# A change to a kernel

A Trainium2 kernel in Tile. Each change is traced through the code before it is run; then its result is given, and at the end why.

## The inputs

From the reference program:

~~~python
D_MODEL = 1024
BATCH = 1
SEQ = 2048
DEPTH = 1
D_CONV = 1024
CONV_WIDTH = 31
RWKV_HEAD = 64
RWKV_HEADS = D_MODEL // RWKV_HEAD
D_RWKV = RWKV_HEADS * RWKV_HEAD
DECAY_LORA = 64
AAA_LORA = 64
TS_WIDTH = 3 * D_RWKV + DECAY_LORA + AAA_LORA
SPLITS = (D_CONV, 2 * D_CONV, 3 * D_CONV, 3 * D_CONV + TS_WIDTH, 3 * D_CONV + TS_WIDTH + D_RWKV, 3 * D_CONV + TS_WIDTH + D_RWKV + D_MODEL)
D_IN = 3 * D_CONV + TS_WIDTH + D_RWKV + 2 * D_MODEL
RWKV_SPLITS = (D_RWKV, 2 * D_RWKV, 3 * D_RWKV, 3 * D_RWKV + DECAY_LORA)
RMS_EPS = 1e-6
LN_EPS = 1e-5
GN_EPS = 64e-5
L2_EPS = 1e-12
kernel_name = 'hybrid_conformer_conv_rwkv7_adaln'
_drawn_inputs = setup_inputs
def setup_inputs(seed: int = 0) -> dict:
    key = jax.random.key(seed)
    ks = jax.random.split(key, 24)
    f32 = jnp.float32
    nrm = lambda k, shape, s: jax.random.normal(k, shape, f32) * s
    L = DEPTH
    return {
        'x': nrm(ks[0], (BATCH, SEQ, D_MODEL), 1.0),
        'c': nrm(ks[1], (BATCH, D_MODEL), 1.0),
        'ada_w': nrm(ks[2], (L, D_MODEL, 3 * D_MODEL), 0.5 * D_MODEL ** -0.5),
        'ada_b': nrm(ks[3], (L, 3 * D_MODEL), 0.01),
        'norm_g': 1.0 + nrm(ks[4], (L, D_MODEL), 0.1),
        'w_in': nrm(ks[5], (L, D_MODEL, D_IN), D_MODEL ** -0.5),
        'conv_k': nrm(ks[6], (L, CONV_WIDTH, D_CONV), CONV_WIDTH ** -0.5),
        'conv_b': nrm(ks[7], (L, D_CONV), 0.01),
        'conv_ln_g': 1.0 + nrm(ks[8], (L, D_CONV), 0.1),
        'conv_ln_b': nrm(ks[9], (L, D_CONV), 0.01),
        'w_conv_out': nrm(ks[10], (L, D_CONV, D_MODEL), D_CONV ** -0.5),
        'rwkv_mu': jax.random.uniform(ks[11], (L, TS_WIDTH), f32, 0.0, 1.0),
        'rwkv_w0': jax.random.uniform(ks[12], (L, D_RWKV), f32, -6.0, -1.0),
        'rwkv_w2': nrm(ks[13], (L, DECAY_LORA, D_RWKV), 0.1 * DECAY_LORA ** -0.5),
        'rwkv_a0': nrm(ks[14], (L, D_RWKV), 0.1),
        'rwkv_a2': nrm(ks[15], (L, AAA_LORA, D_RWKV), 0.5 * AAA_LORA ** -0.5),
        'rwkv_k_k': 0.85 + nrm(ks[16], (L, D_RWKV), 0.05),
        'rwkv_k_a': 1.0 + nrm(ks[17], (L, D_RWKV), 0.05),
        'rwkv_r_k': nrm(ks[18], (L, RWKV_HEADS, RWKV_HEAD), 0.1),
        'rwkv_gn_g': 1.0 + nrm(ks[19], (L, D_RWKV), 0.1),
        'rwkv_gn_b': nrm(ks[20], (L, D_RWKV), 0.01),
        'w_rwkv_out': nrm(ks[21], (L, D_RWKV, D_MODEL), D_RWKV ** -0.5),
        'w_out': nrm(ks[22], (L, D_MODEL, D_MODEL), D_MODEL ** -0.5),
        'final_g': 1.0 + nrm(ks[23], (D_MODEL,), 0.1),
    }
def setup_inputs(seed=0):
    import zlib
    import numpy as np
    out = dict(_drawn_inputs(seed))
    spreads = {}
    factors = {'ada_b': 8.0,
     'conv_b': 8.0,
     'conv_ln_g': 7.354,
     'conv_ln_b': 64.0,
     'rwkv_w2': 8.0,
     'rwkv_a0': 8.0,
     'rwkv_k_k': 5.188,
     'rwkv_k_a': 5.671,
     'rwkv_gn_g': 5.049,
     'rwkv_gn_b': 64.0}
    for name, (base, spread) in spreads.items():
        noise = np.random.default_rng([zlib.crc32(name.encode()), seed]).standard_normal(out[name].shape)
        drawn = base * np.exp(spread * noise) if base else spread * noise
        out[name] = __import__('jax').numpy.asarray(drawn.astype(out[name].dtype))
    for name, factor in factors.items():
        out[name] = (out[name] * factor).astype(out[name].dtype)
    return out
~~~

## The kernel

This version passes the check below. Parts that the changes do not touch are left out, as marked.

~~~python
import math
from contextlib import ExitStack
import concourse.bass as bass
import concourse.tile as tile
from concourse import mybir
from concourse.masks import make_identity
from concourse._compat import with_exitstack
F32 = mybir.dt.float32
F32R = mybir.dt.float32r
I32 = mybir.dt.int32
AF = mybir.ActivationFunctionType
ALU = mybir.AluOpType
AX = mybir.AxisListType
PSUM = bass.MemoryType.PSUM
# ... lines 15 to 20 left out
CH = 64
NCH = TB // CH
# ... lines 23 to 62 left out
LCH, LNORM, LXN, LLOW = 3.4, 30.0, 12.0, 8.0
# ... lines 64 to 78 left out
def hybrid_block(ctx: ExitStack, tc: tile.TileContext, x, vecs, convk, w2a2, final_g, ada, w_in, w_co, w_ro, w_o, crow, out,
# ... lines 80 to 121 left out
    clock, bank, done, grp, blk = [0.0], [0.0], set(), {}, {}
    def te(us):
        clock[0] += us
        return nc.tensor
# ... lines 126 to 129 left out
    class Thread:
        def __init__(self, gen, rank, hp):
            self.gen, self.rank, self.hp, self.cond, self.delay, self.since = gen, rank, hp, None, 0.0, clock[0]
            threads.append(self)
        def ready(self):
            if self.since is None:
                if not self.cond():
                    return False
                self.since = clock[0]
            return clock[0] >= self.since + self.delay
        def resume(self):
# ... lines 141 to 146 left out
            self.since = clock[0] if self.cond is None else None
    def pick(jobs):
        for n, j_ in enumerate(jobs[:look[0]]):
# ... lines 150 to 155 left out
    def compose(jobs):
        while jobs or threads:
# ... lines 158 to 165 left out
            if j_ is None:
                clock[0] += 0.25
# ... lines 168 to 200 left out
    def ogate(n, half):
        back = kept.setdefault(("o", n), [dp.tile([P, KT, P], F32R, name=f"k{p_}_o{n[0]}_{n[1]}", tag=f"k{p_}_o{n[0]}_{n[1]}")
                                          for p_ in "hl"])
        hs = slice(half * 4, half * 4 + 4)
        st, gr, hi = hx("w_st"), hx("w_gr"), hx("w_hi")
        behind(nc.sync.dma_start(st.rearrange("p (k n) -> p k n", k=4), wsrc["o"][n][:, hs, :]))
# ... lines 207 to 211 left out
        behind(nc.scalar.copy(hi.bitcast(F32R), st))
# ... lines 213 to 215 left out
        for d_, s_ in zip(back, (hi, st)):
            behind(nc.sync.dma_start(d_[:, hs, :].bitcast(F32), s_.rearrange("p (k n) -> p k n", k=4)))
    pending = [(name, n) for name in ("ro", "co") for n in range(KT)]
    def keep(name, n, half):
        back = kept.setdefault((name, n), [dp.tile([P, KT, P], F32R, name=f"k{p_}_{name}{n}", tag=f"k{p_}_{name}{n}")
                                           for p_ in "hl"])
        hs = slice(half * 4, half * 4 + 4)
        st, hi = hx("w_st"), hx("w_hi")
        behind(nc.sync.dma_start(st.rearrange("p (k n) -> p k n", k=4), wsrc[name][n][:, hs, :]))
        yield LLD
        behind(nc.scalar.copy(hi.bitcast(F32R), st))
# ... lines 227 to 229 left out
        for d_, s_ in zip(back, (hi, st)):
            behind(nc.sync.dma_start(d_[:, hs, :].bitcast(F32), s_.rearrange("p (k n) -> p k n", k=4)))
    ada_ld, front_ld = [None], []
    def load_w(name, n, hl=None, held=None):
# ... lines 234 to 244 left out
        with tc.high_priority(HP):
            nc.scalar.copy(hi, st)
# ... lines 247 to 259 left out
    def mm3k(ps, w, a, k):
# ... lines 261 to 263 left out
        for t, (ww, aa) in enumerate(((whi, ahi), (whi, alo), (wlo, ahi))):
            for q in range(ms):
                qs = slice(q * NS, q * NS + NS)
                lastpe[0] = te(0.113 * 2 / ms).matmul(ps[:, qs], ww[:, k, :], aa[k][:, qs], start=(k == 0 and t == 0 and q == 0),
                                 stop=(k == KT - 1 and t == 2 and q == ms - 1), skip_group_check=ms > 1).ins
# ... lines 269 to 275 left out
    def ada_cols(srow, pool, tag, bufs, pairs):
        for n, (rows, dsts) in enumerate(pairs):
# ... lines 278 to 290 left out
    def xload0():
        xs = []
        for i in range(NTT // 2):
            xt = l3.tile([P, 2, D], F32, name="x0", tag="uv", bufs=2)
# ... lines 295 to 302 left out
    l3 = late.enter_context(tc.tile_pool(name="l3", bufs=3))
    lt = late.enter_context(tc.tile_pool(name="lt", bufs=2))
# ... lines 305 to 311 left out
    pa = late.enter_context(tc.tile_pool(name="pa", bufs=PAB, space=PSUM))
# ... lines 313 to 374 left out
    def xnorm(b, tts, wait):
        yield wait
        for tt in tts:
# ... lines 378 to 393 left out
            for kh in range(2):
# ... lines 395 to 399 left out
                for i in range(4):
                    te(0.108).transpose(pt[:, i, :], xh[kh][:, i * P:(i + 1) * P], ident)
                bank[0] = clock[0] + 3.6
# ... lines 403 to 412 left out
    def hsplit(h, k, src):
        hi = hp.tile([P, TB], F32R, name="h_hi", tag="h_hi", bufs=HB)
        lo = hp.tile([P, TB], F32R, name="h_lo", tag="h_lo", bufs=HB)
        with tc.high_priority(HP):
            nc.scalar.copy(hi, src)
# ... lines 418 to 436 left out
    def hprep0(xs, ada_steps):
# ... lines 438 to 452 left out
        for k in range(KT):
# ... lines 454 to 459 left out
            for tt in range(NTT):
                nc.tensor.matmul(pt[:, tt, :], xs[tt][:, k * P:(k + 1) * P], dg[:, tt, :], start=(tt == 0),
                                 stop=(tt == NTT - 1), skip_group_check=True)
# ... lines 463 to 465 left out
            for i, ti in enumerate(tiles_):
# ... lines 467 to 476 left out
            for i, ti in enumerate(tiles_):
# ... lines 478 to 504 left out
    def prow(e):
        return slice(64, 128) if e == 0 else slice(0, 64)
    def vrow(e):
        return slice(0, 64) if e == 0 else slice(64, 128)
    kcol, rcol = prow, vrow
    def pair(b, G, q_, pr, uv, Asb, rn, res, flags):
# ... lines 511 to 519 left out
        behind(nc.scalar.copy(wl, wf))
        for i in range(2):
            sl = slice(64 * i, 64 * i + 64)
# ... lines 523 to 525 left out
        te(0.227).matmul(pw, wl[:, 0, :], lora[0], start=True, stop=False)
        te(0.227).matmul(pw, wlo[:, 0, :], lora[0], start=False, stop=True)
        M = e1.tile([P, TB], F32, name="M", tag="M")
        nc.scalar.activation(M, pw, AF.Tanh, scale=0.5, bias=w0h[:, pr:pr + 1])
        pq = pa.tile([P, TB], F32, name="aux", tag="aux")
        te(0.227).matmul(pq, wl[:, 1, :], lora[1], start=True, stop=False)
        te(0.227).matmul(pq, wlo[:, 1, :], lora[1], start=False, stop=True)
        ta = e1.tile([P, TB], F32, name="ta", tag="ta", bufs=1)
        nc.scalar.activation(ta, pq, AF.Tanh, scale=0.5, bias=a0h[:, pr:pr + 1])
        nc.scalar.activation(M, M, AF.Identity, scale=1.0, bias=1.0)
        for half in range(2):
            cs = slice(half * TB // 2, (half + 1) * TB // 2)
            nc.vector.tensor_tensor_scan(out=M[:, cs], data0=keepm, data1=M[:, cs], initial=0.0, op0=ALU.mult, op1=ALU.add)
        E1 = e1.tile([P, NCH, CH + 1], F32, name="E1", tag="E1", bufs=1)
# ... lines 540 to 543 left out
        pe = l3.tile([P, NCH], F32, name="pe", tag="pe", bufs=4)
# ... lines 545 to 547 left out
        KR = l3.tile([P, NCH // 2, 4 * CH], F32, name="KR", tag="KR", bufs=KRB)
        BK = l3.tile([P, NCH // 2, 4 * CH], F32, name="BK", tag="BK", bufs=BKB)
# ... lines 550 to 571 left out
        pss = pa.tile([P, NCH // 2, 2], F32, name="aux", tag="aux")
        for c in range(NCH):
            te(0.078).matmul(pss[prow(c % 2), c // 2, :], sq[:, c * CH:c * CH + CH], hones, start=True, stop=True,
               skip_group_check=True)
# ... lines 576 to 587 left out
        for c4 in range(NCH // 4):
            if c4:
                yield LA2
            pA = [pa.tile([P, 2, 256], F32, name="aux", tag="aux") for _ in range(2)]
            for c in range(4):
                for hh in range(2):
                    cc, e = (c4 * 4 + c) // 2, c % 2
                    es = slice(e * 128, e * 128 + 128)
                    hs = slice(64 * hh, 64 * hh + 64)
                    te(0.166).matmul(pA[hh][:, c // 2, es], BK[hs, cc, es], KR[hs, cc, es],
                       start=(c == 0), stop=(c == 3), skip_group_check=True)
            for hh in range(2):
                nc.vector.tensor_tensor(
                    out=Asb[:, hh, c4 * 4:c4 * 4 + 4, :].rearrange("p (a e) n -> p a (e n)", e=2),
                    in0=pA[hh], in1=flat(maskA).unsqueeze(1).broadcast_to([P, 2, 256]), op=ALU.mult)
        for e in range(2):
            sl = prow(e)
            tri = Asb[sl, :, e::2, kcol(e)]
            ENT[TRE].tensor_tensor(out=tri, in0=tri, in1=rq[sl].rearrange("p c h -> p h c").unsqueeze(3).broadcast_to(
                [64, 2, NCH // 2, CH]), op=ALU.mult)
        flags.add(("A", q_))
        BKe = BK.rearrange("p a (e n) -> p (a e) n", e=2)
        nc.gpsimd.tensor_tensor(out=BKe, in0=BKe, in1=pe.unsqueeze(2).broadcast_to([P, NCH, 2 * CH]), op=ALU.mult)
# ... lines 611 to 616 left out
        nc.scalar.copy(rh, rk)
        lo = e1.tile([P, TB], F32R, name="s_lo", tag="sq")
        nc.gpsimd.tensor_tensor(out=lo, in0=rk, in1=rh.bitcast(F32), op=ALU.subtract)
        yield (lambda: G < 2 or ("norm", G - 2) in done, LVV)
        pv = pa.tile([P, 4, P], F32, name="aux", tag="aux")
        for tt in range(NTT):
            te(0.108).transpose(pv[:, tt, :], vv[:, tt * P:(tt + 1) * P], ident)
        for e in range(2):
            nc.scalar.copy(uv[vrow(e), e::2, q_, :], pv[vrow(e)])
        pb = pa.tile([P, TB], F32, name="aux", tag="aux")
        te(0.227).matmul(pb, bones, rh, start=True, stop=False)
        te(0.227).matmul(pb, bones, lo, start=False, stop=True)
        nc.scalar.copy(rk, pb)
        nc.gpsimd.tensor_tensor(out=vv, in0=rk, in1=vv, op=ALU.mult)
        flags.add(("B", q_))
        yield LST
        behind(nc.sync.dma_start(bv_dram[b][pr], vv))
        tk = l3.tile([P, NCH, P], F32, name="tk", tag="tk", bufs=TKB)
        yield (lambda: not q_ or G < 1 or ("chain", G - 1) in done, LTK)
        for c4 in range(NCH // 4):
            if c4:
                yield LTK
            pt = pa.tile([P, 4, P], F32, name="aux", tag="aux")
            for c in range(4):
                cc, e = (c4 * 4 + c) // 2, c % 2
                te(0.108).transpose(pt[:, c, :], BK[:, cc, e * 128:e * 128 + 128], ident)
            nc.scalar.copy(tk[:, c4 * 4:c4 * 4 + 4, :], pt)
        res.update(KR=KR, tk=tk, pe=pe)
        flags.add(("T", q_))
        done.add(("pair", G, q_))
    inv, full = {}, {}
    def inverse(G):
        As, rn, uv, R = grp[G]
        dA = dp.tile([2, 2, NCH // 2, 2, 2, 32, 32], F32, name="dA", tag="dA", bufs=2)
        dT = dp.tile([32, 2, 2, NCH // 2, 2, 2, 32], F32, name="dT", tag="dT", bufs=2)
        At = full[G]
        yield LDA
        for e in range(2):
            for bk in range(2):
                sl = slice(64 - 64 * e + 32 * bk, 96 - 64 * e + 32 * bk)
                behind(nc.sync.dma_start(dA[:, :, :, e, bk].rearrange("q h c s t -> s (q h) c t"),
                                         At[sl, :, :, e::2, sl].rearrange("p q h c t -> p (q h) c t")))
        yield LLA
        La = lt.tile([P, 32, 32], F32, name="La", tag="La", bufs=1)
        dAl = dA.rearrange("q h c e k s t -> (q h c e k) s t")
        for half in range(2):
            behind(nc.sync.dma_start(La[64 * half:64 * half + 64], dAl))
        yield LLD
        TT = lt.tile([P, 16, 32], F32, name="TT", tag="TT", bufs=1)
        TTf = TT.rearrange("p a b -> p (a b)")
        nc.gpsimd.memset(TT, 0.0)
        nc.gpsimd.memset(TTf[0:64, 0::34], 1.0)
        nc.gpsimd.memset(TTf[64:128, 1::34], 1.0)
        tmp = lt.tile([P, 16, 32], F32, name="itmp", tag="i2")
        for j in range(31):
            ni, nt = j // 2 + 1, 31 - j
            first = nc.gpsimd.tensor_tensor(out=tmp[:, :ni, :nt], in0=La[:, j:j + 1, j + 1:].broadcast_to([P, ni, nt]),
                                            in1=TT[:, :ni, j:j + 1].broadcast_to([P, ni, nt]), op=ALU.mult)
            if j == 0:
                behind(first)
            nc.gpsimd.tensor_tensor(out=TT[:, :ni, j + 1:], in0=TT[:, :ni, j + 1:], in1=tmp[:, :ni, :nt],
                                    op=ALU.add)
        yield LPO
        dTl = dT.rearrange("(i w) q h c e k t -> w (q h c e k) i t", w=2)
        for half in range(2):
            behind(nc.sync.dma_start(dTl[half], TT[64 * half:64 * half + 64]))
        yield LDT
        for e in range(2):
            for bk in range(2):
                sl = slice(64 - 64 * e + 32 * bk, 96 - 64 * e + 32 * bk)
                behind(nc.sync.dma_start(At[sl, :, :, e::2, sl].rearrange("p q h c t -> p (q h) c t"),
                                         dT[:, :, :, :, e, bk, :].rearrange("s q h c t -> s (q h) c t")))
        yield LAS
        T11 = lt.tile([P, 2, 2, NCH // 2, 32], F32, name="T11", tag="i2")
        for e in range(2):
            lo_, hi_ = quarters(e)
            for q in range(2):
                for hh in range(2):
                    behind(nc.vector.transpose(T11[lo_, q, hh], As[q][lo_, hh, e::2, lo_]))
        yield LT1
        inv[G] = T11
    def quarters(e):
# ... lines 699 to 705 stand in the diff
        return clock[0] >= bank[0]
    def last(G, a, b):
        return a
    def merge(G):
        yield (lambda: G in inv, 0.0)
        As, rn, uv, R = grp[G]
        T11 = inv[G]
# ... lines 713 to 737 stand in the diff
        lch = last(G, LCH, 2.8)
        yield (lambda: ("pair", G, 0) in done and ("pair", G, 1) in done and (G < 1 or ("o", G - 1) in done), LUV)
        As, rn, uv, R = grp[G]
        XO = lt.tile([P, NCH, 2, P], F32, name="XO", tag="XO", bufs=1)
        for e in range(2):
            nc.gpsimd.memset(XO[vrow(e), e::2], 0.0)
        for c4 in range(NCH // 4):
# ... lines 745 to 758 stand in the diff
            cc, e = c // 2, c % 2
            pr_ = prow(e)
            es = slice(e * 128, e * 128 + 128)
            Se = lt.tile([P, 2, P], F32, name="Se", tag="Se", bufs=1)
            for q in range(2):
                nc.scalar.mul(Se[:, q, :], Sg[:, q, :], R[q]["pe"][:, c:c + 1])
            if c:
                yield lch
            xo = px.tile([P, 4, P], F32, name="xo", tag="xo")
            for q in range(2):
                te(0.22).matmul(xo[:, q, :], R[q]["KR"][:, cc, es], Sg[:, q, :], start=(q == 0), stop=(q == 1),
                   skip_group_check=True)
            nc.vector.tensor_tensor(out=XO[:, c], in0=xo[:, 0:2], in1=XO[:, c], op=ALU.add)
            yield lch
            home = (prow(e), vrow(e))
            for q, hh in heads:
                hs = slice(64 * hh, 64 * hh + 64)
                te(0.118).matmul(xo[home[hh], q, hs], As[q][pr_, hh, c, kcol(e)], XO[pr_, c, q, hs],
                   start=(q == 0), stop=(q == 1), skip_group_check=True)
            for hh in range(2):
                hs = slice(64 * hh, 64 * hh + 64)
                nc.vector.tensor_tensor(out=uv[pr_, c, :, hs], in0=xo[home[hh], 0:2, hs],
                                        in1=rn[pr_, :, cc, hh].unsqueeze(2).broadcast_to([64, 2, 64]), op=ALU.mult)
            yield lch
            for q in range(2):
                te(0.22).matmul(xo[:, 2 + q, :], R[q]["tk"][:, c, :], uv[:, c, q, :], start=False, stop=(q == 1),
                   skip_group_check=True)
            for hh in range(2):
                hs = slice(64 * hh, 64 * hh + 64)
                nc.vector.tensor_tensor(out=Sg[hs, :, hs], in0=xo[hs, 2:4, hs], in1=Se[hs, :, hs], op=ALU.add)
        done.add(("chain", G))
        O = uv[:, 0:NCH // 2]
        for c4 in range(NCH // 4):
            yield (late_free, 0.0)
            po = pl.tile([P, 2, 2, P], F32, name="late", tag="late")
            for c, q, hh in turns(c4):
                e = c % 2
                hs = slice(64 * hh, 64 * hh + 64)
                te(0.07).matmul(po[vrow(e), c // 2 % 2, q, hs], As[q][:, hh, c, rcol(e)], uv[:, c, q, hs],
                   start=(c // 2 % 2 == 0 and q == 0 and hh == 0), stop=(c // 2 % 2 == 1 and q == 1 and hh == 1),
                   skip_group_check=True)
            bank[0] = clock[0] + LCH
            for e in range(2):
                sl = slice(4 * c4 + e, 4 * c4 + 4, 2)
                nc.vector.tensor_tensor(out=O[vrow(e), 2 * c4:2 * c4 + 2], in0=po[vrow(e)], in1=XO[vrow(e), sl], op=ALU.add)
        done.add(("o", G))
        O16 = O.rearrange("p a q (h n) -> p a (q h) n", n=64)
        st = lt.tile([P, 16], F32, name="gst", tag="gst")
        rs = lt.tile([P, 16], F32, name="grs", tag="grs")
        def r4(a):
            return a.rearrange("p (a b) -> p a b", a=NTT)
        def bc(a):
            return r4(a).unsqueeze(3).broadcast_to([P, NTT, 4, 64])
        nc.vector.tensor_reduce(out=r4(st), in_=O16, axis=AX.X, op=ALU.add)
        nc.vector.tensor_scalar(out=st, in0=st, scalar1=1.0 / 64, scalar2=None, op0=ALU.mult)
        nc.gpsimd.tensor_tensor(out=O16, in0=O16, in1=bc(st), op=ALU.subtract)
        for half in range(2):
            Dm = lt.tile([P, 8, 64], F32, name="Dm", tag="oc", bufs=OCB)
            nc.scalar.activation(Dm.rearrange("p (a b) n -> p a b n", a=2), O16[:, half * 2:half * 2 + 2], AF.Square)
            nc.vector.tensor_reduce(out=st[:, half * 8:half * 8 + 8], in_=Dm, axis=AX.X, op=ALU.add)
        nc.vector.tensor_scalar(out=st, in0=st, scalar1=1.0 / 64, scalar2=GN_EPS, op0=ALU.mult, op1=ALU.add)
        rt = lt.tile([P, 16], F32, name="grt", tag="rs_t")
        nc.vector.tensor_scalar(out=rs.bitcast(I32), in0=st.bitcast(I32), scalar1=-0.5, scalar2=float(0x5F3759DF),
                                op0=ALU.mult, op1=ALU.add)
        for _ in range(3):
            nc.gpsimd.tensor_tensor(out=rt, in0=rs, in1=rs, op=ALU.mult)
            nc.gpsimd.tensor_tensor(out=rt, in0=rt, in1=st, op=ALU.mult)
            nc.gpsimd.tensor_scalar(out=rt, in0=rt, scalar1=-0.5, scalar2=1.5, op0=ALU.mult, op1=ALU.add)
            nc.gpsimd.tensor_tensor(out=rs, in0=rs, in1=rt, op=ALU.mult)
        nc.gpsimd.tensor_tensor(out=O16, in0=O16, in1=bc(rs), op=ALU.mult)
        yield last(G, LNORM, 22.0)
        for q in range(2):
            pr = 2 * g + q
            yield (late_free, 0.0)
            po = pl.tile([P, NTT, P], F32, name="late", tag="late")
            for tt in range(NTT):
                te(0.108).transpose(po[:, tt, :], O[:, tt, q, :], ident)
            bank[0] = clock[0] + LCH
            oc = lt.tile([P, TB], F32, name="oc", tag="oc", bufs=OCB)
            nc.scalar.activation(oc, flat(po), AF.Identity, scale=hgg[:, pr:pr + 1], bias=hgb[:, pr:pr + 1])
# ... lines 839 to 902 left out
    def lnorm_first(pb, part):
# ... lines 904 to 920 left out
        elif part == 1:
# ... lines 922 to 924 left out
            te(0.9).matmul(ps, ones, ln0["ys"], start=True, stop=True)
            bank[0] = clock[0] + LCH
            ln0["mean"] = ln0["ys"]
            nc.scalar.copy(ln0["mean"], ps)
# ... lines 929 to 946 left out
        else:
# ... lines 948 to 950 left out
            te(0.9).matmul(ps, ones, qs, start=True, stop=True)
            bank[0] = clock[0] + LCH
# ... lines 953 to 993 left out
    def lora_split(b, ps):
# ... lines 995 to 999 left out
        lo_, hi_ = slice(0, 64), slice(64, 128)
        parts = ((lw, lo_, hi_), (la, hi_, lo_))
        for dst, sl, _ in parts:
            nc.scalar.copy(dst[sl], lf[sl])
# ... lines 1004 to 1008 left out
        for dst, _, os_ in parts:
            behind(nc.scalar.copy(dst[os_], lx[os_]))
# ... lines 1011 to 1013 left out
    def gate_cols(g):
        for half in range(2):
            hs = slice(half * TB, half * TB + TB)
            sr = hx("sr")
            behind(nc.sync.dma_start(sr, srow_d[hs].unsqueeze(0).broadcast_to([P, TB])))
            ats = []
            for k in (2 * g, 2 * g + 1):
                ats.append(hx("gt"))
                behind(nc.sync.dma_start(ats[-1], ada[16 + k][:, hs]))
# ... lines 1023 to 1037 left out
    def ada_steps():
        for k, _ in enumerate(ada_cols(srow, l3, "As", 2, [((k, 8 + k), (mod[:, k:k + 1], mod[:, 8 + k:9 + k]))
                                                             for k in range(KT)])):
            ks, gs = slice(k, k + 1), slice(8 + k, 9 + k)
# ... lines 1042 to 1056 left out
    def start_group(b, g):
        G = b * len(groups) + g
# ... lines 1059 to 1099 left out
    def start_pairs(b, g):
        G = b * len(groups) + g
        flags = flagd[G]
        def pstart(q):
            yield (lambda: ("lora", b) in done
                   and (("A", 0) in flags if q else G < 1 or ("B", 1) in flagd[G - 1]), (LLOW if not q and g == 0 else 0.0))
            if not q:
                uv = l3.tile([P, NCH, 2, P], F32, name="uv", tag="uv", bufs=2)
                full[G] = l3.tile([P, 2, 2, NCH, P], F32, name="As", tag="As", bufs=2)
                As = [full[G][:, q_] for q_ in range(2)]
                rn = lt.tile([P, 2, NCH // 2, 2], F32, name="rn", tag="rn")
                grp[G] = (As, rn, uv, rdic[G])
            As, rn, uv, R = grp[G]
            yield from pair(b, G, q, 2 * g + q, uv, As[q], rn, R[q], flags)
# ... lines 1114 to 1130 left out
    def cjob(b, n):
        def take(ppc):
# ... lines 1133 to 1137 left out
            hi = (xp.tile([P, TB], F32R, name="m_hi0", tag="hx") if n < HXB else
                  e1.tile([P, TB], F32R, name="m_hi0", tag="la") if n == HXB else
                  e1.tile([P, NCH, CH + 1], F32R, name="m_hi0", tag="E1", bufs=1).rearrange("p a b -> p (a b)")[:, :TB])
            if b + 1 == NPB:
                lo = hp.tile([P, TB], F32R, name="m_lo0", tag="h_lo", bufs=HB)
            elif not n:
                w4["lo"] = l3.tile([P, 2, 2, NCH, P], F32R, name="m_lo0", tag="As", bufs=2).rearrange(
# ... lines 1145 to 1147 left out
            nc.scalar.copy(hi, mr0[n])
# ... lines 1149 to 1164 left out
    def ojob(b, cb):
# ... lines 1166 to 1174 left out
        for kh in range(2):
            whi, wlo = ws[kh]
            for tt in range(NTT):
                ts_ = slice(tt * P, tt * P + P)
                o_ = pts[tt // 2][:, tt % 2, :]
                for k in range(4):
                    kk = kh * 4 + k
                    st_ = kk == 0 and tt % 2 == 0
                    te(0.113).matmul(o_, m0[0][kk][:, ts_], whi[:, k, :], start=st_, stop=False, skip_group_check=True)
                    te(0.113).matmul(o_, m0[0][kk][:, ts_], wlo[:, k, :], start=False, stop=False, skip_group_check=True)
                    lastpe[0] = te(0.113).matmul(o_, m0[1][kk][:, ts_], whi[:, k, :], start=False, stop=(kk == KT - 1),
                                                 skip_group_check=True).ins
# ... lines 1187 to 1194 left out
        if cb == 3:
# ... lines 1196 to 1199 left out
            for tt in range(NTT):
                for half in range(2):
                    hs = slice(half * TB, half * TB + TB)
                    xt = xts0[4 * half + tt]
                    nc.vector.scalar_tensor_tensor(out=xt, in0=xt, scalar=rs[:, tt:tt + 1], in1=w4["fg"][:, hs],
                                                   op0=ALU.mult, op1=ALU.mult)
                    nc.sync.dma_start(out[b * TB + tt * P:b * TB + tt * P + P, hs], xt)
    flagd, rdic, rest = {}, {}, []
    jobs = []
    for b in range(NB):
        for g in groups:
            G = b * len(groups) + g
# ... lines 1212 to 1283 left out
    def split(hi, lo, src, eng):
        nc.scalar.copy(hi, src)
# ... lines 1286 to 1332 left out
    pa = ctx.enter_context(tc.tile_pool(name="pa2", bufs=1, space=PSUM, reuse_waits="tile"))
# ... lines 1334 to 1337 left out
    def lnorm(b):
# ... lines 1339 to 1356 left out
        for tt in range(NTT):
            nc.tensor.matmul(pvar[:, tt:tt + 1], qs[:, tt * P:tt * P + P], ones[:, 0:1], start=(tt == 0),
                             stop=(tt == NTT - 1), skip_group_check=True)
# ... lines 1360 to 1370 left out
        nc.scalar.copy(rl, flat(prl))
# ... lines 1372 to 1387 left out
    for b in range(NPB, NB):
# ... lines 1389 to 1403 left out
        for cb in range(4):
            end = b + 1 == NB and cb == 3
            cs = slice(cb * 256, cb * 256 + 256)
            pts = [po.tile([P, 2, 256], F32, name="pout", tag="po") for _ in range(2)]
            def part(tt, kh, whi, wlo):
                ts_ = slice(tt * P, tt * P + P)
                o_ = pts[tt // 2][:, tt % 2, :]
                for k in range(4):
                    kk = kh * 4 + k
                    first = kh == 0 and k == 0 and tt % 2 == 0
                    nc.tensor.matmul(o_, mhi[kk][:, ts_], whi[:, k, :], start=first, stop=False, skip_group_check=True)
                    nc.tensor.matmul(o_, mhi[kk][:, ts_], wlo[:, k, :], start=False, stop=False, skip_group_check=True)
                    nc.tensor.matmul(o_, mlo[kk][:, ts_], whi[:, k, :], start=False, stop=(kk == KT - 1),
                                     skip_group_check=True)
# ... lines 1418 to 1423 left out
            def finish(tt):
# ... lines 1425 to 1430 left out
                for half in range(2):
                    hs = slice(half * 512, half * 512 + 512)
                    nc.vector.scalar_tensor_tensor(out=xts[tt][half], in0=xts[tt][half], scalar=rs, in1=fg[:, hs],
                                                   op0=ALU.mult, op1=ALU.mult)
                    nc.sync.dma_start(out[t0:t0 + P, hs], xts[tt][half])
# ... lines 1436 to 1485 left out
~~~

## The check

Each version is built for the chip and then run in the instruction-level simulator with its race detector on. The run must end, and the outputs must be finite and agree with the reference within bounds. A version can fail by a data race, a semaphore race, a deadlock, NaN or inf, wrong values, a read of memory that it has not written, or a refusal by the build. The simulator fills memory that was never written with NaN and refuses most reads of bytes that still belong to an earlier tile. Tile gives a tile its slot at its first write; tiles of one tag take their slots in the order in which the code first writes them, while other ready work may be reordered; a deadlock over slots is found when the kernel is built.

## Change 1, to the kernel above

~~~diff
--- before.py
+++ after.py
@@ -699,7 +699,7 @@
         p0 = 64 - 64 * e
         return slice(p0, p0 + 32), slice(p0 + 32, p0 + 64)
     heads = [(q, hh) for q in range(2) for hh in range(2)]
-    every = [(q, hh, c) for q in range(2) for hh in range(2) for c in range(NCH // 2)]
+    four = [(hh, c, q, e) for hh in range(2) for c in range(NCH // 2) for q in range(2) for e in range(2)]
     def turns(c4):
         return [(4 * c4 + 2 * a + e, q, hh) for a in range(2) for q, hh in heads for e in range(2)]
     def late_free():
@@ -713,25 +713,24 @@
         yield (late_free, 0.0)
         Qs = lt.tile([P, 2, 2, NCH // 2, 32], F32, name="Qs", tag="i2")
         pq = pl.tile([P, 2, 2, NCH // 2, 32], F32, name="late", tag="late")
-        for n, (q, hh, c) in enumerate(every):
-            for e in range(2):
-                lo_, hi_ = quarters(e)
-                te(0.04).matmul(pq[hi_, q, hh, c, :], As[q][lo_, hh, 2 * c + e, hi_], T11[lo_, q, hh, c, :],
-                   start=(n == 0), stop=(n == 15), skip_group_check=True)
-        for e in range(2):
+        for n, (hh, c, q, e) in enumerate(four):
             lo_, hi_ = quarters(e)
-            nc.vector.tensor_copy(Qs[hi_], pq[hi_])
-        bank[0] = clock[0] + 3 * LCH
-        yield LCH
-        for n, (q, hh, c) in enumerate(every):
-            for e in range(2):
-                lo_, hi_ = quarters(e)
-                te(0.04).matmul(pq[lo_, q, hh, c, :], Qs[hi_, q, hh, c, :], As[q][hi_, hh, 2 * c + e, hi_],
-                   start=(n == 0), stop=(n == 15), skip_group_check=True)
+            te(0.028).matmul(pq[(hi_, lo_)[q], q, hh, c, :], As[q][lo_, hh, 2 * c + e, hi_], T11[lo_, q, hh, c, :],
+               start=(n < 4), stop=(n >= 28), skip_group_check=True)
         for e in range(2):
             lo_, hi_ = quarters(e)
             for q in range(2):
-                nc.vector.tensor_copy(As[q][lo_, :, e::2, hi_], pq[lo_, q])
+                nc.vector.tensor_copy(Qs[hi_, q], pq[(hi_, lo_)[q], q])
+        bank[0] = clock[0] + 3 * LCH
+        yield LCH
+        for n, (hh, c, q, e) in enumerate(four):
+            lo_, hi_ = quarters(e)
+            te(0.028).matmul(pq[(lo_, hi_)[q], q, hh, c, :], Qs[hi_, q, hh, c, :], As[q][hi_, hh, 2 * c + e, hi_],
+               start=(n < 4), stop=(n >= 28), skip_group_check=True)
+        for e in range(2):
+            lo_, hi_ = quarters(e)
+            for q in range(2):
+                nc.vector.tensor_copy(As[q][lo_, :, e::2, hi_], pq[(lo_, hi_)[q], q])
         bank[0] = clock[0] + LCH
         done.add(("merge", G))
     def group(b, g, G):
@@ -745,14 +744,19 @@
             if c4:
                 yield LA2
             pv = pa.tile([P, 2, 2, P], F32, name="aux", tag="aux")
-            for c, q, hh in turns(c4):
-                e = c % 2
-                hs = slice(64 * hh, 64 * hh + 64)
-                te(0.072).matmul(pv[prow(e), c // 2 % 2, q, hs], As[q][vrow(e), hh, c, kcol(e)], uv[vrow(e), c, q, hs],
-                   start=(c // 2 % 2 == 0 and q == 0 and hh == 0), stop=(c // 2 % 2 == 1 and q == 1 and hh == 1),
-                   skip_group_check=True)
+            for a in range(2):
+                for q in range(2):
+                    for hh in range(2):
+                        for e in range(2):
+                            c = 4 * c4 + 2 * a + e
+                            hs = slice(64 * hh, 64 * hh + 64)
+                            te(0.045).matmul(pv[(prow, vrow)[hh](e), a, q, hs], As[q][vrow(e), hh, c, kcol(e)],
+                                             uv[vrow(e), c, q, hs], start=(a == 0 and q == 0 and hh == 0),
+                                             stop=(a == 1 and q == 1 and hh == 1), skip_group_check=True)
             for e in range(2):
-                nc.scalar.copy(XO[prow(e), 4 * c4 + e:4 * c4 + 4:2], pv[prow(e)])
+                for hh in range(2):
+                    hs = slice(64 * hh, 64 * hh + 64)
+                    nc.scalar.copy(XO[prow(e), 4 * c4 + e:4 * c4 + 4:2, :, hs], pv[(prow, vrow)[hh](e), :, :, hs])
         yield (lambda: ("merge", G) in done and (G < 1 or ("chain", G - 1) in done), LCH)
         Sg = S[g]
         for c in range(NCH):
~~~

### Trace

1. Hunks in order.
 - Hunk 1 replaces the list `every` (16 entries, q, hh, c) by `four` (hh, c, q, e).
 - Hunk 2, in `merge`: both matmul rounds into `pq` (tag `late`) send q=1 to the other 32-partition quadrant, with new start/stop conditions. The copies into `Qs` (tag `i2`) and `As` are split per q.
 - Hunk 3, in `group`: the matmuls into `pv` (tag `aux`) send hh=1 to `vrow(e)` instead of `prow(e)`. The ScalarE copies into `XO` are split per hh.
 - No pool tag, tile shape or semaphore is altered.

2. Sizes. `hgg`-side code and `XO` use NCH chunks of CH=64. TB's line is left out, but `stop=(n == 15)` over `every` (2·2·NCH/2 entries) gives NCH//2=4, so NCH=8 and TB=512. `four` then has 2·4·2·2=32 entries, which agrees with `n >= 28` as the last four. `pq` is 2·2·4·32=512 fp32, exactly one 2 KiB bank. `pv` is 2·2·128=512 fp32, also one bank.

3. Names. `every` is gone; its two printed uses are both in `merge` and both replaced. Any use in left-out lines cannot be seen. `quarters`, `prow`, `vrow` exist before they are called.

4. Merge, round one, by hand. `quarters(0)` gives lo=64:96, hi=96:128; `quarters(1)` gives lo=0:32, hi=32:64.
 - n=0 (hh0,c0,q0,e0): out 96:128, K rows 64:96, start.
 - n=1 (q0,e1): out 32:64, K rows 0:32, start.
 - n=2 (q1,e0): out 64:96, K rows 64:96, start.
 - n=3 (q1,e1): out 0:32, K rows 0:32, start.
 - n=16 (hh1,c0,q0,e0): out 96:128 again, no start.
 - n=28..31: the same four quadrants, stop.

 Does one start wipe another's sums? Each quadrant gets exactly one start, as its first write. The Trainium skill's PSUM page says a start clears bits over the bank and the quadrants written only, so later disjoint columns overwrite. Every column block is written once per quadrant. The flags are right.

5. Does any quadrant of `pq` receive writes from two row tiles in round one? Quadrants 3 and 2 come only from rows 64:96; quadrants 1 and 0 only from rows 0:32. One row tile per quadrant, so no conflict.

6. Copies to `Qs`: `Qs[hi_, q]` from `pq[(hi_, lo_)[q], q]`, both [32,2,4,32]. For q=1, e=0 it moves 64:96 to 96:128. It is a VectorE PSUM read with one tensor input, and the chain already moves `xo[home[hh], ...]` to `uv[pr_, ...]` across partitions on VectorE. All of `Qs[hi_]` is written for both q, and round two reads only `Qs[hi_, q]`. No unwritten byte.

7. Round two: n=0 (q0,e0) out 64:96, rows 96:128; n=1 out 0:32, rows 32:64; n=2 (q1,e0) out 96:128, rows 96:128; n=3 out 32:64, rows 32:64. Starts again hit each quadrant once. Now quadrant 2 is written from row tile 96 after round one wrote it from row tile 64. Can those overlap, or can n=0 write while VectorE still reads quadrant 2 for (e=0,q=1)? Tile orders same-bank accesses of two engines within a tensor, and the copies are traced before n=0. So n=0 waits for the copies, which wait for every round-one matmul. Closed.

8. Copies back: `As[q][lo_, :, e::2, hi_]` from `pq[(lo_, hi_)[q], q]`, [32,2,4,32] on both sides. The result for q=1 sits in `hi_` and is read from there. Values match the old ones.

9. Group, `pv`, first trip c4=0, a=0, q=0:
 - hh0,e0: c=0, K rows `vrow(0)`=0:64, out `prow(0)`=64:128, columns 0:64, start.
 - hh0,e1: c=1, K rows 64:128, out `prow(1)`=0:64, start.
 - hh1,e0: c=0, K rows 0:64, out `vrow(0)`=0:64, columns 64:128, no start.
 - hh1,e1: c=1, K rows 64:128, out `vrow(1)`=64:128, no start.

 Flags: each half is started once, and hh=1 lands on cleared bits in disjoint columns. The stop falls on a=1,q=1,hh=1. Values would be right if the writes were ordered.

10. Which row tile writes which quadrant? Out 0:64 now receives (hh0,e1) from rows 64:128, and directly behind it (hh1,e0) from rows 0:64. Out 64:128 receives (hh0,e0) from rows 0:64 and (hh1,e1) from rows 64:128. That is two row tiles into one bank and the same quadrants, unlike the old loop, where all writes to `prow(e)` came from `vrow(e)`.

11. Does something order the pair? Both are TensorE instructions on one tile `pv`, with no engine between them. The middle trip (a=0,q=1) and the last (a=1,q=1) repeat the same four tile positions with no wait. Tile gives two TensorE instructions queue order only, and is documented as unsafe for writes of different row tiles into one bank.

 In-order completion does not help: the Trainium skill's page on TensorE says matmuls in different row groups start about 4 ns apart and run concurrently. Its PSUM page says that writes from different row tiles of one mode into one bank × quadrant raise a collision. Here the tiles (64,0) and (0,0) are both 64×64 and write 64 fp32 columns. By contrast `pA` gives each hh row half its own tile, and `xo[home[hh], ...]` uses one row tile `pr_` per chunk. Nothing printed closes this.

12. Remaining places. The ScalarE copies `XO[prow(e), 4*c4+e:4*c4+4:2, :, hs]` from `pv[(prow, vrow)[hh](e), :, :, hs]` are [64,2,2,64] on both sides. The four copies cover what the old two covered, reading only written columns. They wait on the matmuls through Tile. `XO[vrow(e), e::2]` is still zeroed by the memset.

13. Weighing: the merge hunks keep one row tile per quadrant in each round and are sound. The `pv` loop makes unordered writes of two row tiles meet in one bank and quadrant, in adjacent instructions on every trip. That is a PSUM bank conflict, expected to be reported as a race before any value matters. The remaining doubt is whether the simulator's detector models conflicts within TensorE.

Verdict before the run: it fails with a data race (chance of passing: 22 in 100).

### Result

The version failed with a data race.

~~~text
PsumBankConflict: PSUM bank conflict (core 0): PE WRITE(aux_2487) and the earlier PE WRITE(aux_2487) both use PSUM bank 6, partitions 0-31, and nothing orders them: the earlier instruction is PE instruction #1218 and engine PE is only synchronized with PE instructions through #1124. PSUM collision: two Tensor Engine matmuls from different row tiles (stationary operands at SBUF partitions 64 and 0, tiling mode 64x64) write the same PSUM bank quadrant (partitions 0-63 and 0-63) without ordering. The PE array runs different row tiles of one tiling mode concurrently; on trn2 this is NRT error 1004 (PSUM_COLLISION) at 4 or more fp32 columns per matmul and silently wrong sums at 1-2 columns.
Prior Instruction I-2489 :  PE Matmult out=[dt.float32@aux_2487_set:[[512, 64], [1, 64]]] in=[dt.float32@uv_1181_set+131328:[[2048, 64], [1, 64]], dt.float32@As_1182_set+262272:[[4096, 64], [1, 64]]] start_tensor_calc=True stop_tensor_calc=False tile_size=(64, 64) tile_position=(64, 0) 
Current Instruction I-2490 :  PE Matmult out=[dt.float32@aux_2487_set+64:[[512, 64], [1, 64]]] in=[dt.float32@uv_1181_set+64:[[2048, 64], [1, 64]], dt.float32@As_1182_set+1088:[[4096, 64], [1, 64]]] start_tensor_calc=False stop_tensor_calc=False tile_size=(64, 64) tile_position=(0, 0) 
~~~

## Trying a fix

Steps 10 and 11 found this fault. I-2489 (PE #1218) is hh0,e1 from row 64 and I-2490 is hh1,e0 from row 0, both on partitions 0-63 of aux_2487. PE is synchronized only through #1124. Each row tile needs its own bank.

~~~diff
--- before.py
+++ after.py
@@ -744,5 +744,5 @@
             if c4:
                 yield LA2
-            pv = pa.tile([P, 2, 2, P], F32, name="aux", tag="aux")
+            pv = [pa.tile([P, 2, 2, 64], F32, name="aux", tag="aux") for _ in range(2)]
             for a in range(2):
                 for q in range(2):
@@ -751,11 +751,11 @@
                             c = 4 * c4 + 2 * a + e
                             hs = slice(64 * hh, 64 * hh + 64)
-                            te(0.045).matmul(pv[(prow, vrow)[hh](e), a, q, hs], As[q][vrow(e), hh, c, kcol(e)],
-                                             uv[vrow(e), c, q, hs], start=(a == 0 and q == 0 and hh == 0),
-                                             stop=(a == 1 and q == 1 and hh == 1), skip_group_check=True)
+                            te(0.045).matmul(pv[e][(prow, vrow)[hh](e), a, q, :], As[q][vrow(e), hh, c, kcol(e)],
+                                             uv[vrow(e), c, q, hs], start=(a == 0 and q == 0),
+                                             stop=(a == 1 and q == 1), skip_group_check=True)
             for e in range(2):
                 for hh in range(2):
                     hs = slice(64 * hh, 64 * hh + 64)
-                    nc.scalar.copy(XO[prow(e), 4 * c4 + e:4 * c4 + 4:2, :, hs], pv[(prow, vrow)[hh](e), :, :, hs])
+                    nc.scalar.copy(XO[prow(e), 4 * c4 + e:4 * c4 + 4:2, :, hs], pv[e][(prow, vrow)[hh](e)])
         yield (lambda: ("merge", G) in done and (G < 1 or ("chain", G - 1) in done), LCH)
         Sg = S[g]
~~~

Tile pv[e] is written only from rows vrow(e), while hh still picks the output half, so all four tile positions stay. Each tile now needs a start in both halves, which the new conditions give. Both sides of every copy are [64,2,2,64]. Two aux slots are live at once, as pA already requires. Slot pressure with other threads and a hidden fault elsewhere remain the risks; both look small. Chance of passing: 88 in 100.

The patched version passed the check.

The run confirms that one `pv` tile per `e`, and so per row tile, closes the conflict, and that the halves chosen by `hh` and their start conditions give right values in the simulator; the patched version was not run on a chip. It cures the fault with no added wait between the matmuls and keeps the four tile positions. It gives up a second `aux` slot per trip. The try's sentence "Each row tile needs its own bank" is stricter than the rule: the kernel before the change had both row tiles write one `pv` bank, each in quadrants of its own, and passed. A bank per row tile is needed here only because the `hh` placement sends both row tiles to the same quadrants with no wait between them. The printed code shows no other place to mend.

## Why change 1 failed

The deciding rule, in the message and on the Trainium skill's PSUM page, is that software must keep writes of different row tiles of one tiling mode in one bank quadrant apart. TensorE program order does not. Before the change `prow(e)` was written only from `vrow(e)`, one row tile per quadrant.

A chip is expected to be harmed too: the PSUM page measured error 1004 for such writes at 4 or more fp32 columns per matmul, and these have 64 (not run on a chip here).

The trace in hindsight. The verdict before the run was right. Steps 10 and 11 decided it.

Step 1 is false where it says the "copies into `Qs` (tag `i2`) and `As` are split per q": the old code already copied `As[q]` inside `for q in range(2)`, so only the `Qs` copy was newly split, and the `As` copy changed its source quadrant for q=1. Step 2 is false where it says the `hgg`-side code uses NCH chunks of CH=64: the printed lines there use `po` of [P, NTT, P] and `oc` of [P, TB], and only `XO` has NCH chunks; the sizes that the step derives do not rest on it.

Step 4 is false where it says "Every column block is written once per quadrant": in each round a quadrant receives only the blocks of one `q`, each of them once. Its finding that the flags are right still holds, since each quadrant is read only for that `q`.

The result settles step 13's doubt whether the detector "models conflicts within TensorE". The patched version keeps the `merge` hunk and passed, which bears out for the simulator that this hunk is sound. Step 3 left uses of `every` in unprinted lines open; the build ran, and the patched version lacks the name too.

To carry over. When a change sends matmul outputs to other PSUM partitions, list for each bank and 32-partition quadrant the operand start partitions of the matmuls writing it. Two different row tiles of one tiling mode there with no wait or explicit drain between them are a conflict, even at disjoint columns and with correct start flags.
